# A change to a kernel

A Trainium2 kernel in raw Bass. Each change is traced through the code before it is run; then its result is given, and at the end why.

## The inputs

From the reference program:

~~~python
D_MODEL = 2048
BATCH = 1
SEQ = 256
DEPTH = 1
LRU_WIDTH = 2560
LRU_HEADS = 20
LRU_HEAD_DIM = LRU_WIDTH // LRU_HEADS
LRU_CONV = 4
LRU_CONV_LEFT = 2
LRU_C = 8.0
CONV_WIDTH = 2048
CONV_GROUPS = 16
SHORT_CONV = 3
SHORT_CONV_LEFT = 1
D_FF = 4 * D_MODEL
ALPHA = float((2 * DEPTH) ** 0.25)
BETA = float((8 * DEPTH) ** -0.25)
LN_EPS = 1e-5
SPLIT_SIZES = (LRU_WIDTH, CONV_WIDTH, CONV_WIDTH, CONV_WIDTH, D_MODEL, D_MODEL)
SPLIT_POINTS = tuple(int(v) for v in np.cumsum(SPLIT_SIZES)[:-1])
IN_COLS = int(sum(SPLIT_SIZES))
_first_inputs = first_inputs
_narrow_inputs = first_inputs
HEAD_DIM = 64
A_HEADS = 8
A_WIDTH = A_HEADS * HEAD_DIM
DILATED_PAIRS = ((128, 1), (512, 4), (2048, 16))
B_WIDTH = 512
CONV_WIDTH_2 = 31
C_Q_HEADS = 16
C_KV_HEADS = 2
C_WIDTH = C_Q_HEADS * HEAD_DIM
C_WINDOW = 128
MIX_WIDTH = A_WIDTH + B_WIDTH + C_WIDTH
IN_WIDTH = sum(IN_WIDTHS)
D_FF_2 = -(-(8 * D_MODEL) // (3 * 256)) * 256
BLOCK = 128
EPS = 1e-6
def setup_inputs(seed=0):
    out = dict(first_inputs(seed))
    for name, value in second_inputs(seed + 1).items():
        if name != "x":
            out[name + "_2"] = value
    return out
def setup_inputs(seed=0):
    import zlib
    import numpy as np
    out = dict(_drawn_inputs(seed))
    spreads = {}
    factors = {'mlp_b2': 8.0,
     'norm1_g_2': 8.0,
     'w_in_2': 8.0,
     'a_q_g_2': 8.0,
     'a_k_g_2': 8.0,
     'conv_w_2': 8.0,
     'conv_b_2': 200.0,
     'conv_ln_g_2': 200.0,
     'conv_ln_b_2': 200.0,
     'c_q_g_2': 8.0,
     'c_k_g_2': 8.0,
     'c_sinks_2': 21.434,
     'w_out_2': 8.0,
     'norm2_g_2': 8.0,
     'w_gate_2': 8.0,
     'w_up_2': 8.0,
     'w_down_2': 8.0}
    for name, (base, spread) in spreads.items():
        noise = np.random.default_rng([zlib.crc32(name.encode()), seed]).standard_normal(out[name].shape)
        drawn = base * np.exp(spread * noise) if base else spread * noise
        out[name] = __import__('jax').numpy.asarray(drawn.astype(out[name].dtype))
    for name, factor in factors.items():
        out[name] = (out[name] * factor).astype(out[name].dtype)
    return out
~~~

## The kernel

This version passes the check below. Parts that the changes do not touch are left out, as marked.

~~~python
from contextlib import ExitStack
import numpy as np
import concourse.bass as bass
from concourse import mybir
P = 128
S = 256
D = 2048
LRU_W, LRU_HEADS = 2560, 20
CONV_W = 2048
D_FF = 4 * D
D_FF2 = 5632
A_HEADS, C_HEADS, C_KV, HD = 8, 16, 2, 64
# ... lines 13 to 43 left out
class Steps:
# ... lines 45 to 50 left out
    def need(self, n=None):
        self.eng.wait_ge(self.sem, self.base + (self.n if n is None else n))
    def enter(self, i, per):
        self.before, self.per = self.base + self.n, per
# ... lines 55 to 60 left out
def ds(a, n):
    return slice(a, a + n) if isinstance(a, int) else bass.ds(a, n)
def build(nc, x_in, prm_in, const_in, w8, w10, out):
    with ExitStack() as ctx:
# ... lines 65 to 79 left out
        (series, _, b3), (hh,), (mx, x_res), (res, bconv, probs, probs_t, vt), (_, squares2) = in_turn(
# ... lines 81 to 85 left out
            [("res", [P, KT, S], F32),
             ("bconv", [P, 4, S], F32),
             ("probs", [P, 3, 2, 3 * P], F32),
             ("probs_t", [P, 2, 2, 3 * P], F32),
             ("vt", [P, 2, 5, P], F32)],
# ... lines 91 to 144 left out
        GA = ctx.enter_context(nc.psum_tensor("ps_a", [P, SN, 512], F32))
# ... lines 146 to 159 left out
        const_ready = sem("const_ready")
        exp_lam = sem("exp_lam")
        xx_hi, xx_lo = sem("xx_hi"), sem("xx_lo")
        u_made, u_hi, u_lo = sem("u_made"), sem("u_hi"), sem("u_lo")
        gate_out = sem("gate_out")
        a_ready, sq_ready = sem("a_ready"), sem("sq_ready")
        tanh_ready, one_minus, root_ready = sem("tanh_ready"), sem("one_minus"), sem("root_ready")
        h_sum, h_hi, h_lo = sem("h_sum"), sem("h_hi"), sem("h_lo")
        vg_made, vg_hi, vg_lo = sem("vg_made"), sem("vg_hi"), sem("vg_lo")
        merged, m_turned, m_kept, m_hi, m_lo = (sem(n) for n in ("merged", "m_turned", "m_kept", "m_hi", "m_lo"))
        z_half, z_kept, acc_out = sem("z_half"), sem("z_kept"), sem("acc_out")
        x_back, x_turned = [sem(f"x_back{s}") for s in range(SN)], sem("x_turned")
        seed_turned, seed_kept = sem("seed_turned"), sem("seed_kept")
        norm_var, norm_sd, norm_scale, norm_tok0, norm_tok1, norm_turned, norm_kept, norm_kept1 = (
            [sem(f"{k}{n}") for n in range(2)]
            for k in ("ln_var", "ln_sd", "ln_scale", "ln_tok0_", "ln_tok1_", "ln_turned", "ln_kept",
                      "ln_kept1_"))
        first_hi, first_lo = sem("first_hi"), sem("first_lo")
        first_turned, first_kept, first_kept1 = sem("first_turned"), sem("first_kept"), sem("first_kept1")
        ff_made, ff_hi, ff_lo, res_seed = sem("ff_made"), sem("ff_hi"), sem("ff_lo"), sem("res_seed")
        nsq, nvar, nsd = ([sem(f"{k}{n}") for n in range(4)] for k in ("norm_sq", "norm_var", "norm_sd"))
        bg_made, bg_sig, b_made = sem("bg_made"), sem("bg_sig"), sem("b_made")
        b_sum, b_mean, b_cent, b_sq, b_var, b_sd, b_norm, b_silu = (
            sem(n) for n in ("b_sum", "b_mean", "b_cent", "b_sq", "b_var", "b_sd", "b_norm", "b_silu"))
        tok_sum, tok_root, tok_ready = sem("tok_sum"), sem("tok_root"), sem("tok_ready")
        head_sq, head_var, head_sd, head_norm, head_turned, head_kept, v_kept = (
            sem(n) for n in ("head_sq", "head_var", "head_sd", "head_norm", "head_turned", "head_kept", "v_kept"))
        score_psum, score_out, peak_ready, exp_done = (
            sem(n) for n in ("score_psum", "score_out", "peak_ready", "exp_done"))
        p_scaled, pt_psum, pt_out, o_psum = (sem(n) for n in ("p_scaled", "pt_psum", "pt_out", "o_psum"))
        mix_hi, mix_lo = sem("mix_hi"), sem("mix_lo")
        sq_summed, b_part = sem("sq_summed"), sem("b_part")
        b_hi, b_lo = sem("b_hi"), sem("b_lo")
        rms_ready = sem("rms_ready")
        gate_sum, gate_act = sem("gate_sum"), sem("gate_act")
        tile_done, tile_out = sem("tile_done"), sem("tile_out")
        out_done = sem("out_done")
        XX_H1, XX_N1, XX_N2 = range(3)
        Q0 = 142
        HEADS_END = (4, 12, 20, 28, 36)
        V_END, MIX_AT = 44, 44
        PAIRS = [(cqt[:, t, :], ckt[:, 0, :], 4, 1) for t in range(8)] + [(aqt[:, t, :], akt[:, t, :], t, 0) for t in range(4)]
        PAIRS_AT, EVERY = 16, 3
        B_MEAN_AT, B_VAR_AT = 45, 48
        MIX_PIECES = ([(0, p) for p in range(4, 8)] + [(1, p) for p in range(4, 8)]
                      + [(s, p) for p in (0, 2, 3, 1) for s in range(2)])
        MIX_END = MIX_AT + len(MIX_PIECES)
        WO_BANKS = (GA[:, 0:2, :], GB[:, 2:4, :], GB[:, 0:2, :], GA[:, 2:4, :])
        W2_BANKS = (GB[:, 0:2, :], GB[:, 2:4, :], GA[:, 0:2, :], GA[:, 2:4, :])
        def normed_tile(b, j):
            return GA[:, 2 * (b % 2) + j % 2, (j // 2) * S:(j // 2) * S + S]
        def heads_of(x):
            return GB[:, 2:4, 0:P] if x == 0 else GB[:, 2 * (x % 2 == 0):2 * (x % 2 == 0) + 2, :]
        def mix_tile(k):
            return xx[:, k, :] if k < 8 else mixc[:, k - 8, :]
        def mixed(n):
            return mix_tile(n + 8 if n < 8 else n - 8)
        def pair_at(m, late):
# ... lines 218 to 225 stand in the diff
            def quad(q, src, at, width):
                for r in range(RING):
                    sp.wait_ge(lo_even if r % 2 == 0 else lo_odd, 2 * q - 1 + r // 2)
                    sp.dma_start(w_raw[:, r, 0:width], src[ds(at + r, 1), :, :].rearrange("a p n -> (a p) n")
                                 ).then_inc(raw_in[r], 16)
            for b in range(8):
                if b >= 4:
                    sp.wait_ge(lo_even if b % 2 == 0 else lo_odd, 1 + (b - 4) // 2)
                sp.dma_start(zz[:, 2 * b:2 * b + 2, :], x_in[:, 2 * b:2 * b + 2, :]).then_inc(x_loaded[b], 16)
                sp.dma_start(w_raw[:, b % 4, 0:N8], w8[b, :, :]).then_inc(raw_in[b % 4], 16)
            sp.dma_start(prm[:, :], prm_in).then_inc(params_in, 16)
            for k in range(2):
                quad(2 + k, w8, 8 + 4 * k, N8)
            sp.dma_start(const[:, :], const_in).then_inc(const_in_sem, 16)
            with sp.Fori(0, 4) as i:
                for k in range(2):
                    quad(6 * i + 4 + k, w10, 8 * i + 4 * k, N10)
                for k in range(4):
                    quad(6 * i + 6 + k, w8, 16 * i + 16 + 4 * k, N8)
            for k in range(2):
                quad(28 + k, w10, 32 + 4 * k, N10)
            with sp.Fori(0, 4) as i:
                quad(i + 30, w8, 4 * i + 80, N8)
            with sp.Fori(0, 4) as i:
                for k in range(2):
                    quad(8 * i + 34 + k, w8, 24 * i + 96 + 4 * k, N8)
                for k in range(2):
                    quad(8 * i + 36 + k, w10, 8 * i + 40 + 4 * k, N10)
                for k in range(4):
                    quad(8 * i + 38 + k, w8, 24 * i + 104 + 4 * k, N8)
            def four(q, pieces):
                for r, at in enumerate(pieces):
                    sp.wait_ge(lo_even if r % 2 == 0 else lo_odd, 2 * q - 1 + r // 2)
                    sp.dma_start(w_raw[:, r, 0:N8], w8[at, :, :]).then_inc(raw_in[r], 16)
            def again(s):
                sp.dma_start(x_res[:, s % 2, :, :], x_in[:, SN * s:SN * s + SN, :]).then_inc(x_back[s], 16)
            sp.wait_ge(pe_piece, 4 * 62)
            again(0)
            again(1)
            for q in range(66, 74):
                if q in (70, 72):
                    sp.wait_ge(x_turned, q // 2 - 34)
                    again(q // 2 - 33)
                quad(q, w8, 4 * (q - 66) + 192, N8)
            with sp.Fori(0, 68) as i:
                quad(i + 74, w8, 4 * i + 224, N8)
            for q, was in enumerate((152, 148, 149, 150, 151, 142, 143, 144, 145, 146, 147), Q0):
                four(q, range(4 * was - 72, 4 * was - 68))
            for q in range(4):
                four(q + 153, [4 * 153 - 72 + 8 * s + p for s, p in MIX_PIECES[4 * q:4 * q + 4]])
            with sp.Fori(0, 70) as i:
                quad(i + 157, w8, 4 * i + 556, N8)
            for j in range(3):
                sp.wait_ge(strip_out, outs(E_FF2 + 63 + j))
                sp.dma_start(out[:, 4 * j:4 * j + 4, :], res[:, 4 * j:4 * j + 4, :]).then_inc(out_done, 16)
            for j in range(4):
                sp.wait_ge(tile_out, j + 1)
                sp.dma_start(out[:, 12 + j, :], res[:, 12 + j, :]).then_inc(out_done, 16)
            sp.wait_ge(out_done, 112)
        @block.tensor
        def _(pe):
# ... lines 287 to 295 left out
            def strip(q, e, group, src, kt, need, per=8, gates_of=None, gates_in=None, nout=SN, free=None,
                      free_bank=None, r0=0, ks=None, at=0, turns=True, by_pairs=False):
                tiles = [(k, j) for k in ks or range(kt) for j in range(nout)]
                main = per if gates_of is None else per - 2
                if free is not None:
# ... lines 301 to 304 left out
                def high(p, needed, begins, by_bank=False):
# ... lines 306 to 308 left out
                    for o, (k, j) in sorted(order, key=lambda o: o[1][1]) if by_bank else order:
                        if j == 0:
                            needed(k)
                        if k == 0 and free_bank is not None:
                            free_bank(j)
                        last = nc.tensor.matmul(group[:, j, :], w_hi[:, r, o * P:o * P + P], moving(src, at + k),
                                                start=begins and k == 0, stop=not begins and k == kt - 1)
                    return last
                def low(p, needed, begins):
                    piece, r = slot(p)
                    lo_ready(piece, r)
                    for o, (k, j) in enumerate(pieces[p]):
                        if j == 0:
                            needed(k)
                        last = nc.tensor.matmul(group[:, j, 0:S], w_lo[:, r, o * P:o * P + P],
                                                moving(src, at + k)[:, 0:S], start=begins and k == 0,
                                                stop=not begins and k == kt - 1)
                    return last
                if not by_pairs:
                    for p in range(len(pieces)):
                        if p % 2 == 0 or not turns:
                            high(p, need, True, free_bank is not None and p == 0)
# ... lines 331 to 334 left out
                        if gates_of is not None:
# ... lines 336 to 349 left out
            def gate_pair(s, e, group, g, r):
# ... lines 351 to 356 left out
                for kind in range(2):
                    cols = slice((8 + kind) * P, (9 + kind) * P)
                    dst, hd = group[:, g % 4, kind * S:kind * S + S], g // 2
                    nc.tensor.matmul(dst, w_hi[:, r, cols], uu[:, hd, 0:S], start=True, stop=False)
                    nc.tensor.matmul(dst, w_hi[:, r, cols], uu[:, hd, S:2 * S], start=False, stop=False)
                    last = nc.tensor.matmul(dst, w_lo[:, r, cols], uu[:, hd, 0:S], start=False, stop=True)
# ... lines 363 to 394 left out
            def token_pieces(pieces, banks, src, kt, need, apart=None, begun=False):
                for q, r, _ in pieces:
                    piece_ready(q, r)
                in_turn = [(run, t, r, run is runs[-1]) for _, r, runs in pieces for run in runs for t in range(2)]
                if apart is not None:
                    in_turn.sort(key=lambda o: o[1])
                for o, ((k, to, at, n), t, r, ends) in enumerate(in_turn):
                    if to == 0 and t == 0:
                        need(k)
                    hi, lo = w_hi[:, r, at:at + n], w_lo[:, r, at:at + n]
# ... lines 405 to 411 left out
                    elif apart is not None and o == len(in_turn) // 2 - 1:
                        last.then_inc(apart, 1)
            def by_token(q, banks, src, kt, need, per=8, nout=SN, beside=None, apart=None, begun=False):
# ... lines 415 to 424 left out
                single = len(pieces) if apart is None else len(pieces) - 2
                for p in range(single):
                    if beside is not None:
                        beside(4 * (q - Q0) + p)
                    token_pieces(pieces[p:p + 1], banks, src, kt, need, begun=begun)
                if apart is not None:
# ... lines 431 to 551 left out
                                continue
                            for _, r, runs in pieces:
                                if first and pair == 0 and (c, r) in ((0, 2), (0, 3), (1, 1), (1, 2)):
                                    if (c, r) == (0, 2):
                                        pe.wait_ge(strip_out, outs(e + 2))
                                    turn_seed(((0, 2), (0, 3), (1, 1), (1, 2)).index((c, r)))
                                token_pieces([(q + 4 + pair + c, r, runs)], W2_BANKS[n], ff, 8, need_ff(2 * i))
            mlp(0, True)
            with pe.Fori(0, 7) as i:
                mlp(i + 1)
            pe.wait_ge(acc_out, 37)
            keep_busy(9, GB[:, 0, :])
            turn_normed(1, 0)
            turn_normed(1, 1)
            keep_busy(3, GB[:, 0, :])
            def rms_beside(n, at, need, ready, src, bank):
                def need_and_sum(k):
                    need(k)
                    if k == at:
                        ready()
                        pe.wait_ge(sq_summed, n - 1)
                        column_sum(src[:, 0, :], nvar[n], bank)
                        if n == 2:
                            for blk in range(2):
                                last = nc.tensor.matmul(GB[:, 1, 2 * blk:2 * blk + 2], src[:, 0, blk * P:blk * P + P],
                                                        ones[:, 0:2], start=True, stop=True)
                            last.then_inc(tok_sum, 1)
                return need_and_sum
            strip(138, E_IN2, GB, xx, KT, need_normed(1), free=lambda: pe.wait_ge(acc_out, 37), turns=False)
            pe.wait_ge(const_ready, 1)
            strip(140, E_IN2 + 1, GA, xx, KT, rms_beside(2, 8, nothing, lambda: pe.wait_ge(strip_out, outs(E_IN2 + 1)),
                                                         squares, GB[:, 0, 0:S]))
            pe.wait_ge(const_in_sem, 16)
            def turn_heads(x):
                pe.wait_ge(head_norm, x + 1)
                for j in range(SN if x else 1):
                    for t in range(2):
                        bank = 2 * (x % 2 == 0) + j // 2
                        last = nc.tensor.transpose(GB[:, bank, (j % 2) * S + t * P:(j % 2) * S + t * P + P],
                                                   hnb[:, t, j * P:j * P + P], ident)
                last.then_inc(head_turned, 1)
            def scores(n):
                qt, kt_, _, _ = PAIRS[n]
                if n in (0, 4, 8):
                    pe.wait_ge(head_kept, {0: 2, 4: 3, 8: 5}[n])
                if n == 0:
                    pe.wait_ge(strip_out, outs(E_IN2 + 2))
                if n >= 1:
                    pe.wait_ge(score_out, n)
                if PAIRS_AT + EVERY * n > B_MEAN_AT:
                    pe.wait_ge(b_mean, 1)
                if PAIRS_AT + EVERY * n > B_VAR_AT:
                    pe.wait_ge(b_sd, 1)
                for hd in range(2):
                    part = slice(64 * hd, 64 * hd + 64)
                    nc.tensor.matmul(GA[:, hd, 0:P], qt[part, 0:P], kt_[part, 0:P], start=True, stop=True)
                    last = nc.tensor.matmul(GA[:, hd, P:3 * P], qt[part, P:S], kt_[part, 0:S], start=True, stop=True)
                last.then_inc(score_psum, 1)
            def transposes(n):
# ... lines 611 to 618 stand in the diff
                        last = nc.tensor.transpose(GA[:, 2 + hd, cols], probs[:, n % 3, hd, cols], ident)
# ... lines 620 to 650 stand in the diff
                    column_sum(bpart[:, 0, :], b_sum, GA[:, 1, 0:S])
                if m == B_VAR_AT:
                    pe.wait_ge(score_out, 11)
                    pe.wait_ge(b_part, 2)
                    column_sum(bpart[:, 0, :], b_var, GA[:, 1, 0:S])
            pe.wait_ge(strip_out, outs(E_IN2 + 1))
            by_token(Q0, GB[:, 2:4, :], xx, KT, nothing, nout=2, beside=beside)
            pe.wait_ge(nsd[2], 1)
            pe.wait_ge(tok_root, 1)
            by_token(Q0 + 1, GB[:, 0:2, :], xx, KT, nothing, beside=beside)
            pe.wait_ge(head_kept, 1)
            pe.wait_ge(v_kept, 1)
            by_token(Q0 + 3, GB[:, 2:4, :], xx, KT, nothing, beside=beside)
            pe.wait_ge(head_kept, 2)
            by_token(Q0 + 5, GB[:, 0:2, :], xx, KT, nothing, beside=beside)
            pe.wait_ge(head_kept, 3)
            by_token(Q0 + 7, GB[:, 2:4, :], xx, KT, nothing, beside=beside)
            pe.wait_ge(head_kept, 4)
            by_token(Q0 + 9, GB[:, 0:2, :], xx, KT, nothing, beside=beside)
            def need_mix(k):
                if 4 <= k < 8:
                    pe.wait_ge(b_hi, 1)
                    pe.wait_ge(b_lo, 1)
                else:
                    n = k - 8 if k >= 8 else k + 8
                    pe.wait_ge(mix_hi, n + 1)
                    pe.wait_ge(mix_lo, n + 1)
            def narrow_piece(m, banks, p):
                q, r = Q0 + m // 4, m % 4
                tiles = [(2 * p + o // SN, o % SN, slice(o * P, o * P + P)) for o in range(8)]
                hi_ready(q, r)
                if p == 4:
                    for j in range(0, SN, 2):
                        nc.tensor.matmul(banks[:, j // 2, :], w_hi[:, r, 0:P], zero[:, 0:1].to_broadcast([P, 2 * S]),
                                         start=True, stop=False)
                for half_at in (0, S):
                    for k, j, cols in tiles:
                        if half_at == 0 and j == 0:
                            need_mix(k)
                        nc.tensor.matmul(banks[:, j // 2, (j % 2) * S:(j % 2) * S + S], w_hi[:, r, cols],
                                         mix_tile(k)[:, half_at:half_at + S], start=False, stop=False)
                lo_ready(q, r)
                for k, j, cols in tiles:
                    last = nc.tensor.matmul(banks[:, j // 2, (j % 2) * S:(j % 2) * S + S], w_lo[:, r, cols],
                                            mix_tile(k)[:, 0:S], start=False, stop=k == 3 and j % 2 == 1)
                last.then_inc(pe_piece, 1)
            for m, (s, p) in enumerate(MIX_PIECES, MIX_AT):
                beside(m)
                if p == 4:
                    pe.wait_ge(*((head_kept, 5) if s == 0 else (v_kept, 2)))
                narrow_piece(m, GB[:, 2 - 2 * s:4 - 2 * s, :], p)
            strip(157, E_MIX + 2, GA, mix_tile, KT, nothing, free=lambda: pe.wait_ge(mix_lo, 12))
            strip(159, E_MIX + 3, GB, mix_tile, KT, nothing, free=out_before(E_MIX + 3))
            def need_n2(k):
                if k % 4 == 0:
                    pe.wait_ge(xx_hi, 4 * XX_N2 + k // 4 + 1)
                    pe.wait_ge(xx_lo, 4 * XX_N2 + k // 4 + 1)
            def down(q, e, n, first, tiles=range(4), strips=range(4)):
                for j in strips:
                    strip(q + j // 2, e + j, psum[(j + first) % 2], ff, 4, need_ff(n + 16), free=out_before(e + j),
                          r0=2 * (j % 2), at=tiles[0])
# ... lines 712 to 724 left out
            for r in (2, 3):
                hi_ready(226, r)
                lo_ready(226, r)
                for j in range(SN):
                    for k in (2 * r - 4, 2 * r - 3):
                        cols = slice((k % 2 * SN + j) * P, (k % 2 * SN + j) * P + P)
# ... lines 731 to 736 left out
        @block.scalar
        def _(act):
# ... lines 739 to 751 left out
            def hi_of(dst, src, made, n, done):
                act.wait_ge(made, n)
                act.activation(dst, src, ACT.Copy).then_inc(done, 1)
# ... lines 755 to 763 left out
            hi_of(uu[:, :, 0:S], uf[:, :, :], u_made, 1, u_hi)
# ... lines 765 to 767 left out
            def of_r(dst, s, function, way):
                for hd in range(SN):
                    c = way * HT + hd - 4 + 4 * s
                    last = act.activation(dst[:, way, hd, :], gates[:, hd, way, 0, :], function,
                                          scale=decay[:, ds(c, 1)])
                return last
            def three(s, q, e, odd, conv, wide):
                main, other = (GA, GB) if odd else (GB, GA)
                for g in range(8):
# ... lines 777 to 781 left out
                    hd, way = g // 2, g % 2
                    for kind, name in enumerate(("b_a", "b_x")):
                        last = act.activation(gates[:, hd, way, kind, :], other[:, g % 4, kind * S:kind * S + S],
                                              ACT.Sigmoid, bias=prm[:, ds(COL[name] + way * HT + hd - 4 + 4 * s, 1)])
# ... lines 786 to 803 left out
                if conv:
                    hi_of(uu[:, :, 0:S], uf[:, :, :], u_made, s + 1, u_hi)
# ... lines 806 to 812 left out
                hi_of(hh[:, ds(4 * s - 4, 4), 0:S], gates[:, :, 0, 0, :], h_sum, s, h_hi)
# ... lines 814 to 819 left out
            def v_hi(b):
                if b == 0:
                    act.wait_ge(h_lo, 6)
                hi_of(vv[:, 4 * b:4 * b + 4, 0:S], v32[:, 4 * b:4 * b + 4, :], vg_made, min(b + 1, 3), vg_hi)
# ... lines 824 to 960 left out
            def mlp(i, first=False, last=False):
                q, e = 8 * i + 74, 2 * i + E_MLP
                for k in range(2):
# ... lines 964 to 967 left out
                    hi_of(ff[:, 4 * k:4 * k + 4, 0:S], hid[:, k, :, :], ff_made, 2 * i + k + 1, ff_hi)
# ... lines 969 to 989 left out
            mlp(7, last=True)
            for t in range(2):
                root(1, t)
                if t == 0:
                    normalise(1, 0)
                    normalise(1, 1)
            split(138, 2)
            first_blocks(1, 138)
            for b in range(4):
                res_square(2, b)
                split(140, b)
            halves(E_IN2, 4 * 140, GB)
            splits(141)
            split(142, 0)
            rms_root(2, GB[:, 0, 0:S])
            act.wait_ge(tok_sum, 1)
            act.activation(tok_sd[:, :, :].rearrange("p b c -> p (b c)"), GB[:, 1, 0:4], ACT.Sqrt, scale=1.0 / D,
                           bias=eps[:, 1:2]).then_inc(tok_root, 1)
            splits(142, N8, (1, 2))
            halves(E_IN2 + 1, 4 * 142, GA)
            def exps(n):
                act.wait_ge(peak_ready, n + 1)
                b = n % 3
                for hd in range(2):
                    for blk, cols in ((0, slice(0, P)), (1, slice(P, 3 * P))):
                        last = act.activation(probs[:, b, hd, cols], probs[:, b, hd, cols], ACT.Exp,
                                              bias=negm[:, b, blk, hd:hd + 1], accum_out=rsum[:, b, blk, hd:hd + 1])
                if PAIRS[n][3]:
                    for hd in range(2):
                        c = COL["sinks"] + n + 8 * hd
                        last = act.activation(sink[:, b, :, hd], negm[:, b, :, hd], ACT.Exp, bias=prm[:, c:c + 1])
                last.then_inc(exp_done, 1)
            def turned_probs(n):
                act.wait_ge(pt_psum, n + 1)
                if n >= 2:
                    act.wait_ge(o_psum, n - 1)
                act.activation(probs_t[:, n % 2, :, :], GA[:, 2:4, 0:3 * P], ACT.Copy).then_inc(pt_out, 1)
            def head_squares(x):
                act.wait_ge(pe_piece, 4 * Q0 + HEADS_END[x])
                act.activation(hsq[:, :, 0:P] if x == 0 else hsq[:, :, :], heads_of(x), ACT.Square).then_inc(head_sq, 1)
            def head_roots(x):
                n = 8 if x else 2
                act.wait_ge(head_var, x + 1)
                act.activation(hsd[:, :, 0:n], hsum[:, :, 0:n], ACT.Sqrt).then_inc(head_sd, 1)
            def keep_heads(x):
                act.wait_ge(head_turned, x + 1)
                if x == 0:
                    act.activation(ckt[:, 0, :], GB[:, 2, 0:S], ACT.Copy, scale=gqk[:, 1:2]).then_inc(head_kept, 1)
                else:
                    dst = (cqt[:, 0:4, :], cqt[:, 4:8, :], aqt[:, :, :], akt)[x - 1]
                    src = heads_of(x).rearrange("p b (j s) -> p (b j) s", j=2)
                    act.activation(dst, src, ACT.Copy, scale=gqk[:, 0:1] if x == 4 else 1.0).then_inc(head_kept, 1)
            def keep_values(end, tiles, banks):
                act.wait_ge(pe_piece, 4 * Q0 + end)
                act.wait_ge(tok_ready, 1)
                for blk in range(2):
                    last = act.activation(vt[:, blk, tiles, :].rearrange("p n c -> p (n c)"), banks[:, blk, :], ACT.Copy,
                                          scale=tok_r[:, blk, 0:1])
                last.then_inc(v_kept, 1)
            def beside(m):
                if m == V_END:
# ... lines 1051 to 1058 stand in the diff
                    if m == HEADS_END[0]:
                        keep_values(m, slice(4, 5), GB[:, 2:4, P:2 * P])
                    head_squares(HEADS_END.index(m))
                if m - 3 in HEADS_END:
                    keep_heads(HEADS_END.index(m - 3))
                n = pair_at(m, 1)
                if n is not None:
                    exps(n)
                if m - 1 in HEADS_END:
                    head_roots(HEADS_END.index(m - 1))
                if m == 2:
                    act.wait_ge(bg_made, 1)
                    act.activation(bug[:, 4:8, :], bug[:, 4:8, :], ACT.Sigmoid).then_inc(bg_sig, 1)
                if m == B_MEAN_AT:
                    act.wait_ge(b_sum, 1)
                    act.activation(bmean[:, :], GA[:, 1, 0:S], ACT.Copy, scale=1.0 / (4 * P)).then_inc(b_mean, 1)
                if m == B_VAR_AT:
                    act.wait_ge(b_var, 1)
                    act.activation(bsdev[:, :], GA[:, 1, 0:S], ACT.Sqrt, scale=1.0 / (4 * P), bias=eps[:, 1:2]
                                   ).then_inc(b_sd, 1)
                if m == B_VAR_AT + 3:
                    act.wait_ge(b_norm, 1)
                    act.activation(bconv[:, :, :], bconv[:, :, :], ACT.Silu).then_inc(b_silu, 1)
                    hi_of(xx[:, 4:8, 0:S], bconv[:, :, :], b_silu, 1, b_hi)
            def next_inputs(b):
                act.wait_ge(strip_out, outs(E_MIX + b + 1))
                gained_hi(x2, b, "n2_g")
                res_square(3, b)
            for m in range(MIX_END):
                if m == B_MEAN_AT + 2:
                    act.wait_ge(b_cent, 1)
                    act.activation(bsq[:, :, :], bconv[:, :, :], ACT.Square).then_inc(b_sq, 1)
                split(Q0 + (m + 3) // 4, (m + 3) % 4)
                beside(m)
            split(157, 3)
            next_inputs(0)
            splits(158, N8, (0, 1))
            next_inputs(1)
            splits(158, N8, (2, 3))
            splits(159, N8, (0, 1, 2))
            halves(E_MIX + 2, 4 * 159, GA)
            split(159, 3)
            split(160, 0)
            next_inputs(2)
            splits(160, N8, (1, 2, 3))
            splits(161, N8, (0, 1, 2))
            halves(E_MIX + 3, 4 * 161, GB)
            split(161, 3)
            next_inputs(3)
            def silu(n):
                act.wait_ge(gate_sum, n + 1)
                act.activation(hid[:, 0, :, :], hid[:, 0, :, :], ACT.Silu).then_inc(gate_act, 1)
            def ff_hi_of(n, at=0):
                hi_of(ff[:, at:at + 4, 0:S], hid[:, 1, :, :], ff_made, 17 + n, ff_hi)
            splits(162)
            splits(163, N8, (0, 1))
            rms_root(3, GB[:, 1, 0:S])
            splits(163, N8, (2, 3))
            halves(E_FF2, 4 * 163, GA)
            split(164, 0)
            silu(0)
# ... lines 1120 to 1148 left out
        @block.vector
        def _(dve):
# ... lines 1151 to 1170 left out
            def lo_of(dst, src, hi, n, hi_sem, done):
                dve.wait_ge(hi_sem, n)
                dve.tensor_tensor(dst, src, hi.bitcast(F32), ALU.subtract).then_inc(done, 1)
# ... lines 1174 to 1181 left out
            for b in range(8):
                lo_of(xx[:, 2 * b:2 * b + 2, S:2 * S], zz[:, 2 * b:2 * b + 2, :], xx[:, 2 * b:2 * b + 2, 0:S],
# ... lines 1184 to 1218 left out
            def conv_u(s, k):
                for hd in range(SN):
                    y, x, w = uf[:, hd, :], padded[:, hd, k:k + S], column("lru_w", k * HT + hd + 4 * s)
                    if k == 0:
                        ins = dve.tensor_scalar(y, x, w, column("lru_b", hd + 4 * s), ALU.mult, ALU.add)
                    else:
                        own.need(u_taps[hd])
                        ins = dve.scalar_tensor_tensor(y, x, w, y, ALU.mult, ALU.add)
                    if k == 3 and hd == SN - 1:
                        ins.then_inc(u_made, 1)
                    else:
                        u_taps[hd] = own.done(ins)
# ... lines 1231 to 1242 left out
            def times(e, group, dst, vg=True, between=None):
                dve.wait_ge(half_out, e + 1)
                dve.tensor_tensor(half[:, :, :], group[:, :, 0:S], half[:, :, :], ALU.add).then_inc(strip_out, 1)
                if between is not None:
# ... lines 1247 to 1258 left out
            lo_of(uu[:, :, S:2 * S], uf[:, :, :], uu[:, :, 0:S], 1, u_hi, u_lo)
# ... lines 1260 to 1264 left out
            def three(s, q, e, odd, last_heads):
# ... lines 1266 to 1274 left out
                def scans(way, order):
                    for hd in range(SN):
                        own.done(dve.tensor_tensor_scan(gates[:, hd, way, 0, order], aa[:, way, hd, order],
                                                        tt[:, way, hd, order], 0.0, ALU.mult, ALU.add))
# ... lines 1279 to 1284 left out
                times_u(slice(0, 2))
# ... lines 1286 to 1295 left out
                times_u(slice(2, 4))
# ... lines 1297 to 1311 left out
                if not last_heads:
                    lo_of(uu[:, :, S:2 * S], uf[:, :, :], uu[:, :, 0:S], s + 1, u_hi, u_lo)
# ... lines 1314 to 1328 left out
                scans(0, slice(None))
                low(23)
                scans(1, slice(None, None, -1))
# ... lines 1332 to 1337 left out
                def hh_low():
                    lo_of(hh[:, heads_now, S:2 * S], gates[:, :, 0, 0, :], hh[:, heads_now, 0:S], s, h_hi, h_lo)
# ... lines 1340 to 1356 left out
            def v_lo(b):
                lo_of(vv[:, 4 * b:4 * b + 4, S:2 * S], v32[:, 4 * b:4 * b + 4, :], vv[:, 4 * b:4 * b + 4, 0:S],
# ... lines 1359 to 1383 left out
            def m_lo_of(b):
                hi = mx[:, 4 * b:4 * b + 4, 0:S]
                if b < 3:
                    lo_of(mx[:, 4 * b:4 * b + 4, S:2 * S], m32[:, 4 * b:4 * b + 4, :], hi, b + 1, m_hi, m_lo)
# ... lines 1388 to 1483 left out
            def add_tokens(i, q, n, t, count):
# ... lines 1485 to 1492 left out
                blocks = slice(0, 2) if t is None else t
                dve.tensor_tensor(zt[:, blocks, n, :], W2_BANKS[n][:, blocks, :], zt[:, blocks, n, :], ALU.add
                                  ).then_inc(acc_out, 1)
            def mlp(i, first=False, last=False):
                q, e = 8 * i + 74, 2 * i + E_MLP
                for k in range(2):
# ... lines 1499 to 1510 left out
                    lo_of(ff[:, 4 * k:4 * k + 4, S:2 * S], hid[:, k, :, :], ff[:, 4 * k:4 * k + 4, 0:S],
# ... lines 1512 to 1589 left out
                    if k == TAPS2 - 1:
                        ins.then_inc(b_made, 1)
                    else:
                        tap_of[tile] = own.done(ins)
            def taps_by(m):
                return max(0, min(4 * TAPS2, 4 * (m - 2) if m < 12 else 36 if m < 15 else 36 + (88 * (m - 14) + 28) // 29))
            def prepare(n):
                kind, b = PAIRS[n][3], n % 3
                dve.wait_ge(score_psum, n + 1)
                if n >= 3:
                    dve.wait_ge(pt_psum, n - 2)
                dve.tensor_tensor(probs[:, b, :, :], GA[:, 0:2, 0:3 * P],
                                  masks[:, kind, :].unsqueeze(1).to_broadcast([P, 2, 3 * P]), ALU.add).then_inc(score_out, 1)
                dve.wait_ge(score_out, n + 1)
                own.done(dve.reduce_max(peak[:, b, 0, :], probs[:, b, :, 0:P], AX.X))
                own.done(dve.reduce_max(peak[:, b, 1, :], probs[:, b, :, P:3 * P], AX.X))
                own.need()
                if kind == 0:
                    last = dve.tensor_scalar(negm[:, b, :, :], peak[:, b, :, :], -1.0, None, ALU.mult)
                else:
                    for hd in range(2):
                        last = dve.tensor_scalar(negm[:, b, :, hd], peak[:, b, :, hd], column("sinks", n + 8 * hd),
                                                 -1.0, ALU.max, ALU.mult)
                last.then_inc(peak_ready, 1)
            def scale_probs(n):
                b = n % 3
                dve.wait_ge(exp_done, n + 1)
                if PAIRS[n][3]:
                    own.done(dve.tensor_tensor(rsum[:, b, :, :], rsum[:, b, :, :], sink[:, b, :, :], ALU.add))
                    own.need()
                own.done(dve.reciprocal(rsum[:, b, :, :], rsum[:, b, :, :]))
                own.need()
                for blk, cols in ((0, slice(0, P)), (1, slice(P, 3 * P))):
                    part = probs[:, b, :, cols]
                    last = dve.tensor_tensor(part, part, rsum[:, b, blk, :].unsqueeze(2).to_broadcast(
                        [P, 2, cols.stop - cols.start]), ALU.mult)
                last.then_inc(p_scaled, 1)
            def head_variance(x):
                n = 8 if x else 2
                dve.wait_ge(head_sq, x + 1)
                own.done(dve.tensor_reduce(hsum[:, :, 0:n], hsq[:, :, 0:64 * n].rearrange("p b (h d) -> p b h d", d=HD),
                                           AX.X, ALU.add))
                own.need()
                dve.tensor_tensor(hsum[:, :, 0:n], hsum[:, :, 0:n], eps_d[:, :, 0:1].to_broadcast([P, 2, n]),
                                  ALU.add).then_inc(head_var, 1)
            def norm_heads(x):
                n = 8 if x else 2
                dve.wait_ge(head_sd, x + 1)
                own.done(dve.reciprocal(hrn[:, :, 0:n], hsd[:, :, 0:n]))
                own.need()
                if x:
                    dve.wait_ge(head_turned, x)
                dve.tensor_tensor(hnb[:, :, 0:64 * n].rearrange("p b (h d) -> p b h d", d=HD),
                                  heads_of(x).rearrange("p b (h d) -> p b h d", d=HD),
                                  hrn[:, :, 0:n].unsqueeze(3).to_broadcast([P, 2, n, HD]), ALU.mult).then_inc(head_norm, 1)
            def part_of(tiles):
                own.done(dve.tensor_tensor(bpart[:, :, :], tiles[:, 0:2, :], tiles[:, 2:4, :], ALU.add))
                own.need()
                dve.tensor_tensor(bpart[:, 0, :], bpart[:, 0, :], bpart[:, 1, :], ALU.add).then_inc(b_part, 1)
# ... lines 1649 to 1655 stand in the diff
                    norm_heads(HEADS_END.index(m - 1))
                if m == 2:
                    dve.wait_ge(bg_sig, 1)
                    own.need()
                    own.done(dve.tensor_tensor(bpad[:, :, 30:30 + S], bug[:, 0:4, :], bug[:, 4:8, :], ALU.mult))
                    own.need()
                taps(taps_by(m - 1), taps_by(m))
                if m == B_MEAN_AT - 1:
                    dve.wait_ge(b_made, 4)
                    part_of(bconv)
                if m == B_MEAN_AT + 1:
                    dve.wait_ge(b_mean, 1)
                    dve.tensor_tensor(bconv[:, :, :], bconv[:, :, :], each_token(bmean), ALU.subtract).then_inc(b_cent, 1)
                if m == B_VAR_AT + 1:
                    dve.wait_ge(b_sd, 1)
                    own.done(dve.reciprocal(bmean[:, :], bsdev[:, :]))
                    own.need()
                    own.done(dve.tensor_tensor(bconv[:, :, :], bconv[:, :, :], each_token(bmean), ALU.mult))
                if m == B_VAR_AT + 2:
                    own.need()
                    for j in range(4):
                        last = dve.tensor_scalar(bconv[:, j, :], bconv[:, j, :], column("cln_g", j), column("cln_b", j),
                                                 ALU.mult, ALU.add)
                    last.then_inc(b_norm, 1)
                if m == B_VAR_AT + 4:
                    lo_of(xx[:, 4:8, S:2 * S], bconv[:, :, :], xx[:, 4:8, 0:S], 1, b_hi, b_lo)
            def mixed_in(b, banks):
                tiles = res[:, 4 * b:4 * b + 4, :]
                dve.wait_ge(pe_piece, 4 * Q0 + MIX_END - 1 + b)
                dve.tensor_tensor(tiles, banks.rearrange("p b (j s) -> p (b j) s", j=2), tiles, ALU.add).then_inc(strip_out, 1)
                dve.wait_ge(strip_out, outs(E_MIX + b + 1))
                gained_lo(x2, b, 4 * XX_N2, "n2_g")
                narrow.append(E_MIX + b)
            for m in range(MIX_END):
                n = pair_at(m, 2)
                if n is not None:
                    scale_probs(n)
                n = pair_at(m, 0)
                if n is not None:
                    prepare(n)
                if m == B_VAR_AT - 1:
                    dve.wait_ge(b_sq, 1)
                    part_of(bsq)
                lo(Q0 + (m + 3) // 4, (m + 3) % 4)
                beside(m)
            mixed_in(0, GB[:, 2:4, :])
            lo(157, 3)
            mixed_in(1, GB[:, 0:2, :])
            los(158)
            los(159, N8, (0, 1, 2))
            add_total(E_MIX + 2, GA, res[:, 8:12, :])
            lo(159, 3)
            lo(160, 0)
            gained_lo(x2, 2, 4 * XX_N2, "n2_g")
            los(160, N8, (1, 2, 3))
            los(161, N8, (0, 1, 2))
            add_total(E_MIX + 3, GB, res[:, 12:16, :])
            lo(161, 3)
# ... lines 1714 to 1727 left out
            def up_strip(q, e, n):
                strip_before(q, e, GB, hid[:, 1, :, :])
                up_product(n)
                lo_of(ff[:, 0:4, S:2 * S], hid[:, 1, :, :], ff[:, 0:4, 0:S], 17 + n, ff_hi, ff_lo)
# ... lines 1732 to 1758 left out
            lo_of(ff[:, 4:8, S:2 * S], hid[:, 1, :, :], ff[:, 4:8, 0:S], 27, ff_hi, ff_lo)
# ... lines 1760 to 1766 left out
        @block.gpsimd
# ... lines 1768 to 1800 left out
def lay_out(a):
# ... lines 1802 to 1807 left out
    for s in range(1, 6):
        main = tiles_of(strip(w_lru, s) if s < 5 else strip(w_b, 0)).reshape(8, 8, P, P)
        heads = slice(4 * (s - 1), 4 * s)
# ... lines 1811 to 1820 left out
    for i in range(8):
        rows = slice(8 * P * i, 8 * P * (i + 1))
# ... lines 1823 to 1825 left out
    at = np.cumsum([0, 512, 512, 512, 512, 512, 1024, 128, 128])
    aq, ak, av, bu, bg, cq, ck, cv = (w2[:, at[k]:at[k + 1]] for k in range(8))
# ... lines 1828 to 1873 left out
~~~

## The check

Each version is built for the chip and then run in the instruction-level simulator with its race detector on. The run must end, and the outputs must be finite and agree with the reference within bounds. A version can fail by a data race, a semaphore race, a deadlock, NaN or inf, wrong values, a read of memory that it has not written, or a refusal by the build. The simulator fills memory that was never written with NaN and refuses most reads of bytes that still belong to an earlier tile.

## Change 1, to the kernel above

~~~diff
--- before.py
+++ after.py
@@ -218,8 +218,8 @@
             n, rest = divmod(m - PAIRS_AT - late, EVERY)
             return n if rest == 0 and 0 <= n < len(PAIRS) else None
         def values_at(m):
-            n = pair_at(m, 8)
-            return 11 if m == PAIRS_AT + EVERY * 11 + 7 else None if n == 11 else n
+            n, last = pair_at(m, 9), pair_at(m, 8)
+            return last if last is not None and last >= 9 else n if n is not None and n < 9 else None
         block = ctx.enter_context(nc.Block())
         @block.sync
         def _(sp):
@@ -611,8 +611,6 @@
                 pe.wait_ge(p_scaled, n + 1)
                 if n >= 1:
                     pe.wait_ge(pt_out, n)
-                if n >= 2:
-                    pe.wait_ge(mix_lo, n - 1)
                 for hd in range(2):
                     for c in range(3):
                         cols = slice(c * P, c * P + P)
@@ -620,31 +618,30 @@
                 last.then_inc(pt_psum, 1)
             def values(n):
                 v = PAIRS[n][2]
-                pe.wait_ge(pt_out, min(n + 2, 12))
+                pe.wait_ge(pt_out, n + 1)
                 if n >= 1:
                     pe.wait_ge(mix_lo, n)
                 if n in (0, 8):
                     pe.wait_ge(v_kept, 1 + (n == 8))
-                for hd in range(2):
-                    part = slice(64 * hd, 64 * hd + 64)
-                    nc.tensor.matmul(GA[part, 2, 0:S], vt[:, 0, v, part], probs_t[:, n % 2, hd, 0:S], start=True, stop=False)
-                for hd in range(2):
-                    part = slice(64 * hd, 64 * hd + 64)
-                    last = nc.tensor.matmul(GA[part, 2, P:S], vt[:, 1, v, part], probs_t[:, n % 2, hd, S:S + P],
-                                            start=False, stop=True)
+                for keys, block in ((0, 0), (0, 1), (1, 1)):
+                    at = (keys + block) * P
+                    for hd in range(2):
+                        part = slice(64 * hd, 64 * hd + 64)
+                        last = nc.tensor.matmul(GA[part, 2 + block, 3 * P:4 * P], vt[:, keys, v, part],
+                                                probs_t[:, n % 2, hd, at:at + P], start=keys == 0, stop=keys == block)
                 last.then_inc(o_psum, 1)
             def beside(m):
                 if m - 3 in HEADS_END:
                     turn_heads(HEADS_END.index(m - 3))
-                n = pair_at(m, 4)
-                if n is not None:
-                    transposes(n)
                 n = values_at(m)
                 if n is not None:
                     values(n)
                 n = pair_at(m, 0)
                 if n is not None:
                     scores(n)
+                n = pair_at(m, 6)
+                if n is not None:
+                    transposes(n)
                 if m == B_MEAN_AT:
                     pe.wait_ge(score_out, 10)
                     pe.wait_ge(b_part, 1)
@@ -1051,8 +1048,8 @@
                     keep_values(V_END, slice(0, 4), GB[:, 0:2, :])
                 n = values_at(m)
                 if n is not None:
-                    hi_of(mixed(n)[:, 0:S], GA[:, 2, 0:S], o_psum, n + 1, mix_hi)
-                n = pair_at(m, 4)
+                    hi_of(mixed(n)[:, 0:S].rearrange("p (b t) -> p b t", b=2), GA[:, 2:4, 3 * P:4 * P], o_psum, n + 1, mix_hi)
+                n = pair_at(m, 6)
                 if n is not None:
                     turned_probs(n)
                 if m in HEADS_END:
@@ -1649,7 +1646,8 @@
             def beside(m):
                 n = values_at(m)
                 if n is not None:
-                    lo_of(mixed(n)[:, S:2 * S], GA[:, 2, 0:S], mixed(n)[:, 0:S], n + 1, mix_hi, mix_lo)
+                    parts = mixed(n).rearrange("p (h b t) -> p h b t", h=2, b=2)
+                    lo_of(parts[:, 1, :, :], GA[:, 2:4, 3 * P:4 * P], parts[:, 0, :, :], n + 1, mix_hi, mix_lo)
                 if m in HEADS_END:
                     head_variance(HEADS_END.index(m))
                 if m - 1 in HEADS_END:
~~~

### Trace

1. The hunks in order.
- H1, `values_at`: values move from offset 8 to offset 9 for n < 9 and take offset 8 for n ≥ 9.
- H2, PE `transposes`: drops `pe.wait_ge(mix_lo, n - 1)`.
- H3, PE `values`: waits `pt_out >= n + 1`. Six matmuls write `GA[part, 2 + block, 384:512]`, banks 2 and 3 of GA.
- H4, PE `beside`: the order becomes values, scores, transposes, and transposes move from offset 4 to offset 6.
- H5, ACT `beside`: `hi_of` reads `GA[:, 2:4, 384:512]`, and `turned_probs` moves to offset 6.
- H6, DVE `beside`: `lo_of` reads the same region and writes the low half through a 4-D view.

2. Schedule. `PAIRS_AT, EVERY = 16, 3`, 12 pairs, and `MIX_END` = 44 + 16 = 60.
- Scores and prepare are at m = 16+3n, exps at 17+3n, scale_probs at 18+3n.
- Transposes and turned_probs are at 22+3n, from 22 to 55.
- Values are at 25+3n for n = 0..8 (25 to 49), and at 24+3n for n = 9, 10, 11 (51, 54, 57).
- Offsets 8 and 9 have different residues mod 3, so no m yields both. Every n occurs once, in order, below 60.

3. The arithmetic of H3. Probs columns 0:128 are query block 0 against keys 0. Columns 128:256 are block 1 against keys 0, and 256:384 block 1 against keys 1. `at` gives 0, 128, 256, which match.
- (0,0) goes to bank 2 with start and stop.
- (0,1) goes to bank 3 with start, no stop.
- (1,1) goes to bank 3 without start, with stop.
- The heads use partitions 0:64 and 64:128, which are different quadrants. The Trainium skill, "PSUM — Partial Sum Buffer", says a first matmul clears bits only on the quadrants it writes, so hd 1 leaves the bits of hd 0 set.
- No transpose lies between the six matmuls. Clearing bits leaves data intact. The sums are right.

4. Shapes of H5 and H6. `mixed(n)` is [P, 512]. Its half 0:256 viewed as b=2 is [P, 2, 128], equal to `GA[:, 2:4, 384:512]`. `parts[:, 0]` is columns 0:256 and `parts[:, 1]` is columns 256:512. `lo_of` has one PSUM input, on DVE. Both banks at 384:512 are written by values(n) before `o_psum` reaches n+1, so no unwritten byte is read.

5. PE order on banks 2 and 3. For n ≤ 8, m = 25+3n carries values(n), scores(n+3), then transposes(n+1), since 22+3(n+1) = 25+3n. At m=25 these are values(0), scores(3), transposes(1). Values write columns 384:512 and transposes write 0:384 of the same two banks.

6. Values against `turned_probs`. values(n) waits `pt_out >= n + 1`, so turned_probs(n), the ACT read of columns 0:384, is complete. turned_probs(n+1) waits `pt_psum >= n + 2`, which comes after values(n) on PE. For n = 9, 10, 11 values at 51, 54, 57 lie between transposes at 49, 52, 55. `mix_lo >= n` keeps values(n) behind the previous readers of 384:512. These waits close this suspicion.

7. Does transposes(n+1) overlap the readers of values(n)? Take m=25.
- ACT `hi_of` waits only `o_psum >= 1`, then reads `GA[:, 2:4, 384:512]` on all 128 partitions.
- PE continues with scores(3), which waits `score_out >= 3`, given at DVE m=22.
- transposes(1) waits `p_scaled >= 2`, given at DVE m=21, and `pt_out >= 1`, given at ACT m=22. All precede `hi_of(0)` in ACT order.
- So PE writes `GA[:, 2 + hd, 0:384]` with no wait on `mix_hi` or `mix_lo`, while ACT may read other columns of those banks.
- The Trainium skill, "PSUM — Partial Sum Buffer", states that two engines on one bank and quadrant collide even at disjoint columns, with colliding reads returning wrong data.
- The removed wait `mix_lo >= n - 1` would name values(n-2), too early for the new order. In the old order transposes(n+1) at 23+3n came before values(n) at 24+3n, and values waited `pt_out >= n + 2`. The next transposes(n+2) waited `mix_lo >= n + 1`, so the banks were exclusive. That exclusion is gone.

8. The same question for DVE. At m=25 DVE runs prepare(3), `lo(...)`, then `lo_of(0)`, which waits `mix_hi >= 1` and reads banks 2 and 3.
- Nothing orders it against transposes(1) on PE.
- ACT goes from `hi_of(0)` to turned_probs(1), which waits `pt_psum >= 2` and reads `GA[:, 2:4, 0:384]` with no wait on `mix_lo`. That is an unordered ACT read beside a DVE read on the same banks, which the same page counts as a collision.
- The pattern repeats for n = 1..8. At m=49, values(8) is followed by scores(11) and transposes(9), with `p_scaled >= 10` from DVE m=45.
- For n=9, transposes(10) at m=52 waits `p_scaled >= 11` from m=48 and `pt_out >= 10` from m=49. Neither follows `hi_of(9)` at m=51.

9. Can piece waits order these by accident? `beside(m)` runs before the pieces of m, and no piece wait lies between values(n) and transposes(n+1) inside one `beside`. The bodies of `split` and `lo` are left out, but they cannot insert a wait inside PE's `beside`.

10. `probs` ring of 3. prepare(n) at DVE m=16+3n waits `pt_psum >= n - 2`, transposes(n-3), at PE m=13+3n, which is earlier. transposes(n) needs scale_probs(n) at DVE 18+3n, which depends on exps(n) at ACT 17+3n. No cycle arises.

11. `probs_t` ring of 2. turned_probs(n) waits `o_psum >= n - 1`, values(n-2), at PE m ≤ 19+3n, before 22+3n. The slot is protected and the wait can be met.

12. `need_mix` against the new timing. `MIX_PIECES` gives p = 4..7 at m = 44..47 and again at 48..51, with k = 2p, 2p+1 and n = k−8.
- m=47 needs `mix_lo >= 8`: values(7) is at m=46.
- m=52, p=0 needs n = 8, 9: values at 49 and 51.
- m = 54..57 use `b_hi` and `b_lo`.
- m=58, p=1 needs n = 10, 11: values at 54 and 57.
- m=44 needs n = 0, 1, long done. No deadlock follows.

13. `v_kept`. values(8) at m=49 needs 2, given at ACT m=44. values(0) at m=25 needs 1, given at m=4. The later strip on GA waits `mix_lo >= 12`, after `lo_of(11)` at m=57, and turned_probs(11) precedes `hi_of(11)` on ACT.

14. Weighing. Values, shapes and waits are consistent, no deadlock appears, and every byte-level dependency is ordered. The fault found is at bank level: from m=25, PE transposes write banks 2 and 3 of GA while ACT `hi_of(0)` and DVE `lo_of(0)` read those banks with no ordering semaphore. ACT and DVE reads also meet there unordered. The ordering is absent on every schedule, so the forecast is a PSUM bank conflict reported as a data race at the first values pair.

Verdict before the run: it fails with a data race (chance of passing: 27 in 100).

### Result

The version failed with a data race.

~~~text
PsumBankConflict: PSUM bank conflict (core 0): Activation READ(ps_a) and the earlier PE WRITE(ps_a) both use PSUM bank 2, partitions 0-31, and nothing orders them: the earlier instruction is PE instruction #8961 and engine Activation is only synchronized with PE instructions through #8954.
Prior Instruction I-6950 :  PE Matmult out=[dt.float32@ps_a_set+1280:[[2048, 128], [1, 128]]] in=[dt.float32@const_set:[[898, 128], [1, 128]], dt.float32@probs_set+1024:[[2304, 128], [1, 128]]] start_tensor_calc=True stop_tensor_calc=True is_transpose=True tile_size=(128, 128) tile_position=(0, 0) 
Current Instruction I-11942 : ACT Activation wait:S[o_psum]>=1 out=[dt.float32r@mixc_set:[[4096, 128], [1, 256]]] in=[dt.float32@ps_a_set+1408:[[2048, 128], [512, 2], [1, 128]], 0, 1, 0] func=ActivationFunctionType.Copy  update:S[mix_hi]++1
~~~

## Trying a fix

Step 7 found it: I-6950 at offset 1280 is `transposes(1)` in bank 2, and I-11942 at 1408 is `hi_of` waiting `o_psum` >= 1. Step 8 adds DVE. `transposes(n)` must wait for `lo_of(n - 1)`, count n; the removed n - 1 is too small.

~~~diff
--- before.py
+++ after.py
@@ -612,4 +612,5 @@
                 if n >= 1:
                     pe.wait_ge(pt_out, n)
+                    pe.wait_ge(mix_lo, n)
                 for hd in range(2):
                     for c in range(3):
~~~

`lo_of(n - 1)` follows `hi_of(n - 1)`, so both reads end before the transposes, and `turned_probs(n)` inherits that order through `pt_psum`. The new risk is a wait inside one step: at m=25 DVE first needs `scores(3)`, which PE issues before `transposes(1)`, while ACT runs `hi_of(0)` before `turned_probs(1)`. No cycle shows. Slot waits in the left-out `split` and `lo` bodies likely concern pieces already finished, leaving a small risk. Chance of passing: 90 in 100.

The patched version passed the check.

The run confirms the forecast: no cycle appeared, though the forecast guessed at the slot waits in the left-out `split` and `lo`. The patch cures the fault in the simulator and was not run on a chip. It gives up the overlap of transposes(n+1) with the readers of values(n), and keeps the rest of the change. The `mix_lo >= n` wait in `values` is now redundant; no printed line needs the same repair.

## Why change 1 failed

The rule comes from the Trainium skill, "PSUM — Partial Sum Buffer": two engines on one bank and quadrant need an order, even at disjoint columns. Before the change transposes(n+1) came before values(n), which waited `pt_out >= n + 2`, and transposes(n+2) waited `mix_lo >= n + 1`, so no PE write or `turned_probs` read could meet the readers of values(n). By that page an overlap on a chip raises `PSUM_COLLISION` and corrupts reads (not run).

The trace in hindsight. Step 7 decided it and named the reported pair, transposes(1) against `hi_of(0)`.

Step 6: "values at 51, 54, 57 lie between transposes at 49, 52, 55" is false for 57, which follows the last transposes at 55.

Step 7: "All precede `hi_of(0)` in ACT order" holds only for `pt_out`; `score_out` and `p_scaled` are incremented on DVE.

Step 9 excluded only a wait on PE, not one in the left-out `split` or `lo` on ACT or DVE. The message settles it for ACT, which is synchronized only through #8954. The DVE conflicts of step 8 were not reported; the patched version orders them.

To carry over. When a change reorders steps or drops a wait around a shared PSUM bank, check each access to a bank and quadrant by one of PE, ACT and DVE against every access by another of them, at any columns, ACT reads against DVE reads included. Do this for the first trip and again where the schedule offset changes.
